# A change to a kernel

A Trainium2 kernel in raw Bass. Each change is traced through the code before it is run; then its result is given, and at the end why.

## The inputs

From the reference program:

~~~python
D_MODEL = 1024
BATCH = 1
SEQ = 128
DEPTH = 1
DEC_BATCH = 1
DEC_SEQ = 256
PAST_LEN = 128
GRID_W = 64
D_SSM = 512
SSM_GROUP = 16
N_SSM_GROUPS = D_SSM // SSM_GROUP
SSM_STATE = 64
N_DIR = 2
D_GMLP = D_MODEL - D_SSM
GMLP_HEADS = 4
GMLP_HEAD_DIM = D_GMLP // GMLP_HEADS
CHUNK = 128
D_MIX = D_SSM + D_GMLP
D_IN = D_SSM + 2 * D_GMLP
N_EXPERTS = 16
N_EXPERT_GROUPS = 4
EXPERTS_PER_GROUP = N_EXPERTS // N_EXPERT_GROUPS
TOP_K = 2
D_EXPERT = 512
N_MOD = 6
EPS = 1e-6
DT_MIN = 1e-3
DT_MAX = 1e-1
kernel_name = "hybrid_s5_gmlp_grouped_moe_diffusion_step"
~~~

The reference program's inputs, by name, type and shape:

~~~text
x_prompt: float32 [1, 128, 1024]
x_sample: float32 [1, 256, 1024]
c: float32 [1, 1024]
state_ssm_re: float32 [1, 1, 2, 32, 64]
state_ssm_im: float32 [1, 1, 2, 32, 64]
c_ctx: float32 [1024]
norm1_w: float32 [1, 1024]
norm2_w: float32 [1, 1024]
w_mod: float32 [1, 1024, 6144]
b_mod: float32 [1, 6144]
w_in: float32 [1, 1024, 1536]
ssm_a_re: float32 [1, 2, 32, 64]
ssm_a_im: float32 [1, 2, 32, 64]
ssm_log_dt: float32 [1, 2, 32]
ssm_b_re: float32 [1, 2, 32, 64, 16]
ssm_b_im: float32 [1, 2, 32, 64, 16]
ssm_c_re: float32 [1, 2, 32, 16, 64]
ssm_c_im: float32 [1, 2, 32, 16, 64]
ssm_d: float32 [1, 512]
w_glu: float32 [1, 512, 512]
gmlp_ln_w: float32 [1, 512]
gmlp_ln_b: float32 [1, 512]
gmlp_w_s: float32 [1, 4, 128, 128]
gmlp_b_s: float32 [1, 4, 128]
w_out: float32 [1, 1024, 1024]
router_w: float32 [1024, 16]
router_b: float32 [16]
w_gate: float32 [1, 16, 1024, 512]
w_up: float32 [1, 16, 1024, 512]
w_down: float32 [1, 16, 512, 1024]
final_norm_w: float32 [1024]
~~~

## The kernel

This version passes the check below. Parts that the changes do not touch are left out, as marked.

~~~python
from contextlib import ExitStack
import concourse.bass as bass
from concourse import mybir
F32 = mybir.dt.float32
I32 = mybir.dt.int32
U32 = mybir.dt.uint32
ALU = mybir.AluOpType
ACT = mybir.ActivationFunctionType
AX = mybir.AxisListType
P = 128
D = 1024
KD = D // P
DS = 512
NT = 3
CH = 4
NC = 97
TOK = NC * CH
T0 = [0, 132, 260]
GP = 16
Q = 2 * GP
ROWS = 98
LAT = 33
HEADS = 4
# ... lines 24 to 27 left out
UNIT = 4096
# ... lines 29 to 31 left out
class Steps:
# ... lines 33 to 38 left out
    def settle(self, n=None):
        self.eng.wait_ge(self.sem, self.n if n is None else n)
def build(nc, io):
    ctx = ExitStack()
    with ctx:
        sems = {}
        def S(name):
            if name not in sems:
                sems[name] = ctx.enter_context(nc.semaphore(name))
            return sems[name]
        arena = ctx.enter_context(nc.sbuf_tensor("arena", [P, 9 * UNIT + 16128], F32))
# ... lines 50 to 54 left out
        bank = [psum[:, i, :] for i in range(8)]
        def view(off, *dims):
            n = 1
            for x in dims:
                n *= x
            v = arena[:, off:off + n]
            if len(dims) == 2:
                v = v.rearrange("p (a b) -> p a b", a=dims[0])
            if len(dims) == 3:
                v = v.rearrange("p (a b c) -> p a b c", a=dims[0], b=dims[1])
            if len(dims) == 4:
                v = v.rearrange("p (a b c d) -> p a b c d", a=dims[0], b=dims[1], c=dims[2])
            return v
        def slot(s):
            return s * UNIT
        F = 9 * UNIT
        X = view(F, NT, D)
        h1T = view(F + 3072, KD, TOK)
        yT = h1T
        U = view(F + 6176, GP, NC)
        L = view(F + 7728, GP, P)
        wglu = view(F + 9776, 4, DS)
        ugT = view(F + 11824, HEADS, TOK)
# ... lines 78 to 88 stand in the diff
        prod1 = view(F + 10800, Q, 16)
        prod2 = view(F + 11312, Q, 16)
        Bt = view(slot(7), 2, Q, P)
        V = view(slot(5), 2 * ROWS, 32)
        prm = slot(6) + 2176
# ... lines 94 to 106 stand in the diff
        actT = view(F + 13312, 4, P)
        sg = view(F + 13824, 2, P)
# ... lines 109 to 111 left out
        def small(*dims):
            n = 1
            for x in dims:
                n *= x
            v = view(cur[0], *dims)
            cur[0] += n
            assert cur[0] <= F + 16128
            return v
# ... lines 120 to 128 stand in the diff
        pt1, pt2 = small(2, 2, GP), small(2, 2, GP)
        st = small(32)
# ... lines 131 to 142 left out
        arow = temp(P)
        adrow = temp(P)
        dtr = temp(4)
# ... lines 146 to 152 left out
        pwC = temp(2, 4, Q)
        s0c = small(2, Q)
# ... lines 155 to 160 stand in the diff
        w_out = io["w_out"][0].rearrange("(k p) n -> p k n", p=P)
        wg = io["w_gate"][0].rearrange("e (k p) n -> p e k n", p=P)
        wu = io["w_up"][0].rearrange("e (k p) n -> p e k n", p=P)
        wd = io["w_down"][0].rearrange("e (k p) n -> p e k n", p=P)
        def mod_half(m, h):
# ... lines 166 to 175 stand in the diff
            return U[32 * t:32 * t + 32, b:GP:4, :]
# ... lines 177 to 194 left out
        sig, sel, r1, r2, mk, oh1, oh2 = (rtemp(NT, NE) for _ in range(7))
# ... lines 196 to 223 stand in the diff
                        for f in FAM:
                            if name == "gate":
                                sp.wait_ge(S(f"act_done_{f}"), (e - (GROUPS - 1)) * 4)
                            if name == "down":
                                sp.wait_ge(S(f"evac_v_{f}"), (e - (GROUPS - 1)) + 1)
# ... lines 229 to 243 stand in the diff
                for g in range(GROUPS):
                    load(g, r * GROUPS + g)
            load(0, NE - 1)
            for f in FAM:
                sp.wait_ge(S(f"evac_v_{f}"), NE - 2 + 1)
            sp.dma_start(fnw, io["final_norm_w"].partition_broadcast(P)).then_inc(S("fnw_in"), 16)
            sp.wait_ge(S("states_copied"), 1)
            for ri, name in enumerate(("out_re", "out_im")):
                dst = io[name].rearrange("a b d (g t) n -> (a b d g) (t n)", t=2)
                sp.dma_start(dst, statesT[32 * ri:32 * ri + 32, :]).then_inc(S("out_done"), 16)
            for t in range(NT):
                sp.wait_ge(S("final_done"), t + 1)
                dst = io["out_p"][0] if t == 0 else io["out_s"][0, (t - 1) * P:t * P, :]
                sp.dma_start(dst, X[:, t, :]).then_inc(S("out_done"), 16)
            sp.wait_ge(S("out_done"), 16 * 5)
        @block.tensor
# ... lines 260 to 309 stand in the diff
                    pe.wait_ge(S("mod_a_copied"), 1)
                if k >= 2:
                    pe.wait_ge(S("h1_done"), k - 1)
# ... lines 313 to 319 left out
            pe.wait_ge(S("h1_done"), KD)
# ... lines 321 to 334 stand in the diff
                for ri in range(2):
                    for j in range(2):
                        q = 2 * n + j
# ... lines 338 to 352 stand in the diff
                    pe.wait_ge(S("ug_done"), t + 2)
                for k in range(KD):
# ... lines 355 to 369 stand in the diff
                b = (7, 5, 6)[t]
# ... lines 371 to 373 left out
                last.then_inc(S("spatial_ready"), 1)
            pe.wait_ge(S("lat_states"), 1)
            pe.wait_ge(S("ctx_states"), 1)
            pe.wait_ge(S("v_copied"), 16)
            for b in range(4):
                for c in range(4):
                    gp = 4 * c + b
                    out = bank[b][:, c * NC:(c + 1) * NC]
                    mm(out, L[:, gp, :], U[:, gp, :], start=True, stop=False)
                    for d in range(2):
                        for ri in range(2):
                            last = mm(out, CA[:, ri, d * GP + gp, :],
                                      V[:, d * ROWS + d:d * ROWS + d + NC, ri * GP + gp],
                                      start=False, stop=(d == 1 and ri == 1))
# ... lines 388 to 410 stand in the diff
                for k in range(4):
# ... lines 412 to 422 stand in the diff
                for k in range(KD):
# ... lines 424 to 426 left out
            for n in range(6):
                t, h = divmod(n, 2)
                pe.wait_ge(S("h2_done"), t + 1)
# ... lines 430 to 438 left out
            for t in range(NT):
                for k in range(KD):
# ... lines 441 to 453 stand in the diff
                mm(bank[5][:, t * NE:(t + 1) * NE], tri[:, :], mk[:, t, :], start=True, stop=(t == 0))
# ... lines 455 to 458 left out
            last.then_inc(S("ranks_ready"), 1)
# ... lines 460 to 467 stand in the diff
                    k = 4 * h + kk
# ... lines 469 to 489 left out
            def expert(e, g, round_):
# ... lines 491 to 507 left out
                for i, (f, before) in enumerate((("b", "a"), ("c", "b"))):
# ... lines 509 to 515 left out
                    with pe.Else():
                        pe.sem_inc(S(f"gu_ready_{f}"), 4)
                        pe.sem_inc(S(f"down_ready_{f}"), 2)
# ... lines 519 to 523 left out
        def _(act):
            A = nc.scalar.activation
            a = Steps(act, S("act_own"))
            for r0, src in ((0, io["c_ctx"].rearrange("(k p) -> k p", p=P)),
                            (8, io["c"][0].rearrange("(k p) -> k p", p=P)),
                            (16, io["norm1_w"][0].rearrange("(k p) -> k p", p=P)),
# ... lines 530 to 553 stand in the diff
            act.wait_ge(S("dt_in"), 32)
            A(dtr[0:64, 0:2], dtr[0:64, 0:2], ACT.Exp).then_inc(S("dt_ready"), 1)
            act.wait_ge(S("phase_done"), 1)
            A(tp[5][:, :], adcol[:, 0, :], ACT.Exp).then_inc(S("trig_done"), 1)
            A(sincos_out, sincos_in, ACT.Sin).then_inc(S("trig_done"), 1)
            act.wait_ge(S("small_copied"), 1)
            A(sil.rearrange("p k s -> p s k"), vecT[:, 0:16].rearrange("p (s k) -> p s k", s=2),
              ACT.Silu).then_inc(S("sil_ready"), 1)
# ... lines 562 to 565 left out
            A(st[:, 3:6], st[:, 0:3], ACT.Sqrt, bias=epsc[:, 0:1], scale=1.0 / D).then_inc(S("root_done"), 1)
# ... lines 567 to 594 stand in the diff
            act.wait_ge(S("spatial_ready"), 3)
            for b in range(4):
                act.wait_ge(S("y_ready"), b + 1)
# ... lines 598 to 601 left out
            for c in range(4):
                act.wait_ge(S("glu_ready"), c + 1)
                A(sgm[:, c, :], bank[c][:, 0:TOK], ACT.Sigmoid).then_inc(S("sgm_done"), 1)
            for t in range(NT):
# ... lines 606 to 608 left out
                A(st[:, 3 + t:4 + t], st[:, t:t + 1], ACT.Sqrt, bias=epsc[:, 0:1],
                  scale=1.0 / D).then_inc(S("root2_done"), 1)
# ... lines 611 to 657 left out
            for t in range(NT):
# ... lines 659 to 661 left out
                A(st[:, 3 + t:4 + t], st[:, t:t + 1], ACT.Sqrt, bias=epsc[:, 0:1],
                  scale=1.0 / D).then_inc(S("root3_done"), 1)
        @block.vector
        def _(dve):
            V_ = nc.vector
            d = Steps(dve, S("dve_own"))
            def v(ins):
                d(ins)
                d.settle()
            tt, ts, stt, cp = V_.tensor_tensor, V_.tensor_scalar, V_.scalar_tensor_tensor, V_.tensor_copy
# ... lines 672 to 674 left out
            tt(adrow[0:64, :].rearrange("q (t n) -> q t n", t=2), arow[0:64, :].rearrange("q (t n) -> q t n", t=2),
               dtr[0:64, 0:2].unsqueeze(2).broadcast_to([64, 2, 64]), ALU.mult).then_inc(S("adt_done"), 1)
            dve.wait_ge(S("vec_ready"), 1)
            cp(vecT[:, 0:96], bank[7][:, 0:96]).then_inc(S("small_copied"), 1)
# ... lines 679 to 682 left out
            dve.sem_inc(S("small_copied"), 1)
# ... lines 684 to 690 left out
            v(ts(rq, r, PI / 2, None, ALU.add))
# ... lines 692 to 705 stand in the diff
            d(V_.memset(pw[:, 0, 0, :], 1.0))
# ... lines 707 to 744 left out
            def halves(o, in0, in1, op):
# ... lines 746 to 757 stand in the diff
                    halves(BB[o][:, :, 32 * t:32 * t + 32], prod1, prod2, op)
                    d.settle()
            for g in range(2):
                part = slice(64 * g, 64 * g + 64)
# ... lines 762 to 792 stand in the diff
                halves(CA[:, 0, :, 32 * t:32 * t + 32], prod1, prod2, ALU.subtract)
# ... lines 794 to 801 left out
            dve.sem_inc(S("params_done"), 1)
            dve.wait_ge(S("unit_used"), 5)
            for b in range(2, 4):
# ... lines 805 to 820 stand in the diff
            d(cp(V[:, LAT, :].rearrange("p (i g) -> p i g", i=2), s0c[:, :, 0:GP]))
            v(cp(V[:, 2 * ROWS - 1, :].rearrange("p (i g) -> p i g", i=2), s0c[:, :, GP:Q]))
            dve.sem_inc(S("v_init"), 1)
# ... lines 824 to 837 left out
            dve.wait_ge(S("ln_in"), 48)
# ... lines 839 to 843 left out
            cp(st[:, 12:15], bv[:, 1, :]).then_inc(S("ln_var"), 1)
            dve.wait_ge(S("ln_root"), 1)
            v(V_.reciprocal(st[:, 20:23], st[:, 16:19]))
            for t in range(NT):
                v(ts(vn[:, t, :], vn[:, t, :], bnag[:, 2 * t:2 * t + 1], st[:, 20 + t:21 + t],
                     ALU.subtract, ALU.mult))
                v(tt(vn[:, t, :], vn[:, t, :], lnw[:, :], ALU.mult))
# ... lines 851 to 862 stand in the diff
                v(tt(o, bank[(7, 5, 6)[t]][:, :].rearrange("p (a b) -> p a b", a=4), bsr, ALU.add))
                tt(o, o, ugT[:, :, T0[t]:T0[t] + P], ALU.mult).then_inc(S("yg_done"), 1)
            dve.wait_ge(S("ctx_states"), 1)
            d(cp(fin[:, :, 0:GP], V[:, LAT - 1, :].rearrange("p (i g) -> p i g", i=2)))
# ... lines 867 to 893 stand in the diff
            dve.wait_ge(S("exp_done"), 1)
# ... lines 895 to 937 left out
            dve.sem_inc(S("int_done"), 1)
            v(tt(r1, bank[5][:, 0:NT * NE].rearrange("p (t e) -> p t e", t=NT),
                 inc.unsqueeze(1).broadcast_to([P, NT, NE]), ALU.add))
            for o, c in ((oh1, 0), (oh2, 3)):
                v(tt(o, o, r1, ALU.mult))
# ... lines 943 to 953 stand in the diff
                cp(hTs[:, 4 * h:4 * h + 4, t * P:(t + 1) * P],
                   bank[n % 4][:, :].rearrange("p (a b) -> p a b", a=4)).then_inc(S("hs_copied_v"), 1)
            for f in FAM:
                dve.sem_inc(S(f"evac_v_{f}"), 1)
            def one_pass(f, e):
# ... lines 959 to 967 left out
                cp(ystage[:, 512:D], bank[5][:, :]).then_inc(S(f"evac_v_{f}"), 1)
            def expert(e):
                one_pass("a", e)
                for i, f in enumerate("bc"):
# ... lines 972 to 974 left out
                    with dve.Else():
                        dve.sem_inc(S(f"act_done_{f}"), 4)
# ... lines 977 to 982 stand in the diff
                v(ts(y0, y0, wts[:, t:t + 1], None, ALU.mult))
                v(stt(y0, y1, wts[:, 3 + t:4 + t], y0, ALU.mult, ALU.add))
                v(tt(y0, y0, g2rows[:, min(t, 1), :], ALU.mult))
                tt(X[:, t, :], X[:, t, :], y0, ALU.add).then_inc(S("x2_done"), 1)
# ... lines 987 to 993 left out
        def _(pool):
            G = nc.gpsimd
            p = Steps(pool, S("pool_own"))
# ... lines 997 to 1012 stand in the diff
            for s in range(32):
# ... lines 1014 to 1024 left out
            pool.wait_ge(S("yg_done"), 3)
            pool.dma_start(router_w, io["router_w"].rearrange("(k p) n -> p k n", p=P)).then_inc(S("rw_in"), 16)
            pool.dma_start(rbrow, io["router_b"].partition_broadcast(P)).then_inc(S("rw_in"), 16)
# ... lines 1028 to 1032 left out
            G.tensor_copy(desc[:, :], desc_i).then_inc(S("tri_done"), 1)
# ... lines 1034 to 1056 left out
def kernel(**inputs):
# ... lines 1058 to 1061 left out
    arrays, io = {}, {}
    for name in IN_NAMES:
        a = np.ascontiguousarray(inputs[name])
        arrays[f"in_{name}"] = a
        io[name] = nc.dram_tensor(f"in_{name}", a.shape, mybir.dt.from_np(a.dtype), kind="ExternalInput").ap()
    for name, shape in OUTS:
        io[name] = nc.dram_tensor(name, shape, F32, kind="ExternalOutput").ap()
# ... lines 1069 to 1071 left out
~~~

## The check

Each version is built for the chip and then run in the instruction-level simulator with its race detector on. The run must end, and the outputs must be finite and agree with the reference within bounds. A version can fail by a data race, a semaphore race, a deadlock, NaN or inf, wrong values, a read of memory that it has not written, or a refusal by the build. The simulator fills memory that was never written with NaN and refuses most reads of bytes that still belong to an earlier tile. The race detector takes semaphore waits and drains, with what follows from them, as order. Queue order serves between TensorE's matmuls and transposes, except in the row-tile case below; on another engine it does not order a compute instruction's write after an earlier compute instruction's read, whatever the distance. It also counts as data races, when nothing orders them, two engines on one PSUM bank and 32-partition quadrant, reads included; two matmuls from different row tiles of one tiling mode into one bank and quadrant; and two Pool instructions in which different Q7 cores both read or both write the same 16 partitions, the cores being counted from each operand's start partition. A wait on an engine's compute instruction covers its earlier compute instructions. Most reads of SBUF or PSUM bytes last written under another tensor's name are refused, padding included.

## Change 1, to the kernel above

~~~diff
--- before.py
+++ after.py
@@ -78,11 +78,11 @@
         vn = view(F + 13376, NT, DS)
         gT = view(F + 13376, 4, TOK)
         xn = view(F + 11824, NT, D)
-        BT = view(slot(3), 2, Q, 16)
-        Bb = view(slot(3) + 1024, 2, Q, 16)
-        Cbd = view(slot(4), 2, Q, 32)
+        BT = view(slot(7), 2, Q, 16)
+        Bb = view(slot(7) + 1024, 2, Q, 16)
+        Cbd = view(slot(8) + 2048, 2, Q, 32)
         CA = view(slot(3), 2, Q, P)
-        BB = [view(slot(5), Q, P), view(F + 3072, Q, P)]
+        BB = [view(slot(5), Q, P), view(slot(2), Q, P)]
         rawB = arena[0:64, slot(6):slot(6) + 2048]
         rawC = arena[0:64, F + 7728:F + 7728 + 2048]
         CT = view(F + 9776, 2, Q, 16)
@@ -94,13 +94,15 @@
         lnw = view(prm, DS)
         lnb = view(prm + 512, DS)
         bsr = view(prm + 1024, HEADS, P)
-        wsraw = view(slot(0), HEADS, P)
-        wsT = view(slot(0) + 512, HEADS, P)
+        wsraw = view(slot(2), HEADS, P)
+        wsT = view(slot(2) + 512, HEADS, P)
         wout = [view(slot(7), KD, 512), view(slot(8), KD, 512)]
-        rows = view(slot(3), 3, 2, D)
+        g1rows = view(F + 6176, 2, D)
+        abrows = view(F + 9776, 2, 2, D)
+        modrows = arena[0:96, F + 8736:F + 8864]
         g2rows = view(F + 10240, 2, D)
-        h2 = view(slot(5), NT, D)
-        h2T = view(slot(6), KD, NT * P)
+        h2 = view(slot(6), NT, D)
+        h2T = view(F + 3072, KD, NT * P)
         hsr = view(slot(7), 6, D)
         hTs = view(F + 3072, KD, SORTED)
         ystage = view(F + 12288, D)
@@ -120,9 +122,8 @@
         ident = small(P)
         vecT = small(P)
         sil = small(KD, 2)
-        modT = small(48, 2)
-        aff1 = small(KD, 2)
-        aff2 = small(KD, 2)
+        modT = small(6, 2, KD)
+        aff1 = small(2, KD)
         Tre = small(2, 2, GP)
         Tim = small(2, 2, GP)
         dt1, dt2 = small(2, 2, GP), small(2, 2, GP)
@@ -155,6 +156,7 @@
         statesT = small(P)
         vrows = view(slot(6) + 2048, P)
         hsd = nc.dram_tensor("sorted_tokens", (SORTED, D), F32, kind="Internal").ap()
+        modd = nc.dram_tensor("modulation_rows", (6, 2, D), F32, kind="Internal").ap()
         ysd = nc.dram_tensor("sorted_outputs", (SORTED, D), F32, kind="Internal").ap()
         w_mod = io["w_mod"][0].rearrange("(k p) n -> p k n", p=P)
         w_in = io["w_in"][0].rearrange("(k p) n -> p k n", p=P)
@@ -166,10 +168,9 @@
             return ("mod", 2 * m + h, w_mod[:, :, m * D + h * 512:m * D + h * 512 + 512])
         def in_part(n):
             return ("in", n, w_in[:, :, n * 512:n * 512 + 512])
-        units = [mod_half(0, 0), mod_half(0, 1), mod_half(1, 0), mod_half(1, 1), in_part(0),
-                 mod_half(2, 0), mod_half(2, 1), in_part(1), mod_half(3, 0), mod_half(3, 1),
-                 in_part(2), mod_half(4, 0), mod_half(4, 1), mod_half(5, 0), mod_half(5, 1)]
-        RING = 3
+        units = [mod_half(0, 0), mod_half(0, 1), mod_half(1, 0), mod_half(1, 1), in_part(0), in_part(1), in_part(2)] \
+            + [mod_half(m, h) for m in range(2, 6) for h in range(2)]
+        RING = 2
         GROUPS = 3
         EROUNDS = NE // GROUPS
         def chunk_dst(t, b):
@@ -196,28 +197,43 @@
         g1, g2, g3, g4 = (rtemp(NT, 4) for _ in range(4))
         q1, q2, q3 = rtemp(4), rtemp(4), rtemp(4)
         desc_i = rtemp(NE).bitcast(I32)
-        sgm = view(slot(5), 4, TOK)
-        xtmp = view(slot(5) + 3072, 512)
+        sgm = view(slot(6), 4, TOK)
+        xtmp = view(F + 6176 + 2048, 512)
         FAM = "abc"
         block = ctx.enter_context(nc.Block())
         @block.sync
         def _(sp):
-            for i, (_, _, src) in enumerate(units):
+            def prologue_unit(i):
                 if i >= RING:
                     sp.wait_ge(S("unit_used"), i - RING + 1)
-                sp.dma_start(view(slot(i % RING), KD, 512), src).then_inc(S(f"unit_in{i % RING}"), 16)
-                if i == 9:
-                    sp.wait_ge(S("params_done"), 1)
-                    sp.dma_start(wglu, io["w_glu"][0].rearrange("(k p) n -> p k n", p=P)
-                                 ).then_inc(S("wglu_in"), 16)
-                    sp.dma_start(lnw, io["gmlp_ln_w"][0].partition_broadcast(P)).then_inc(S("ln_in"), 16)
-                    sp.dma_start(lnb, io["gmlp_ln_b"][0].partition_broadcast(P)).then_inc(S("ln_in"), 16)
-                    sp.dma_start(bsr, io["gmlp_b_s"][0].partition_broadcast(P)).then_inc(S("ln_in"), 16)
-            sp.wait_ge(S("unit_used"), 13)
+                sp.dma_start(view(slot(i % RING), KD, 512), units[i][2]).then_inc(S(f"unit_in{i % RING}"), 16)
+            sp.wait_ge(S("vec_in"), 5 * 16)
+            prologue_unit(0)
+            for i, name in enumerate(("ssm_b_re", "ssm_b_im")):
+                sp.dma_start(rawB[32 * i:32 * i + 32, :],
+                             io[name][0].rearrange("d (g t) n h -> (d g) (t n h)", t=2)).then_inc(S("b_in"), 16)
+            prologue_unit(1)
+            for i, name in enumerate(("ssm_c_re", "ssm_c_im")):
+                for g in range(2):
+                    sp.dma_start(rawC[32 * i:32 * i + 32, :].rearrange("q (h t n) -> q t h n", h=16, t=2)[:, g],
+                                 io[name][0].rearrange("d (g t) h n -> (d g) t h n", t=2)[:, g]
+                                 ).then_inc(S("c_in"), 16)
+            for i in range(2, 7):
+                prologue_unit(i)
+            sp.wait_ge(S("params_done"), 1)
+            sp.dma_start(wglu, io["w_glu"][0].rearrange("(k p) n -> p k n", p=P)).then_inc(S("wglu_in"), 16)
+            sp.dma_start(lnw, io["gmlp_ln_w"][0].partition_broadcast(P)).then_inc(S("ln_in"), 16)
+            sp.dma_start(lnb, io["gmlp_ln_b"][0].partition_broadcast(P)).then_inc(S("ln_in"), 16)
+            sp.dma_start(bsr, io["gmlp_b_s"][0].partition_broadcast(P)).then_inc(S("ln_in"), 16)
+            sp.wait_ge(S("bt_ready"), 16)
             sp.dma_start(wsraw, io["gmlp_w_s"][0].rearrange("h p q -> p h q")).then_inc(S("ws_in"), 16)
+            prologue_unit(7)
+            prologue_unit(8)
             sp.wait_ge(S("v_ready"), 16)
             for h in range(2):
                 sp.dma_start(wout[h], w_out[:, :, h * 512:h * 512 + 512]).then_inc(S("wout_in"), 16)
+            for i in range(9, 15):
+                prologue_unit(i)
             def load(g, e):
                 for name, dst, w in zip(("gate", "up", "down"), eunits(g), (wg, wu, wd)):
                     if not isinstance(e, int) or e >= GROUPS:
@@ -229,15 +245,27 @@
                     src = w[:, e, :, :] if isinstance(e, int) else \
                         w[:, bass.ds(e, 1), :, :].rearrange("p o k n -> p (o k) n")
                     sp.dma_start(dst, src).then_inc(S(f"{name}_in{g}"), 16)
+            sp.wait_ge(S("mod_rows_out"), 1)
+            sp.dma_start(modd.rearrange("m s (k p) -> (m s k) p", p=P), modrows).then_inc(S("modd_in"), 16)
+            sp.wait_ge(S("modd_in"), 16)
+            sp.wait_ge(S("y_ready"), 4)
+            sp.dma_start(g1rows.rearrange("p a b -> p (a b)"),
+                         modd[2].rearrange("s d -> (s d)").partition_broadcast(P)).then_inc(S("g1_in"), 16)
+            sp.wait_ge(S("states_copied"), 1)
+            load(1, 1)
+            sp.wait_ge(S("yt_done"), 4)
+            for i, m in enumerate((4, 3)):
+                sp.dma_start(abrows[:, i].rearrange("p a b -> p (a b)"),
+                             modd[m].rearrange("s d -> (s d)").partition_broadcast(P)).then_inc(S("ab_in"), 16)
             sp.wait_ge(S("unit_used"), 15)
-            sp.wait_ge(S("spatial_ready"), 3)
             load(0, 0)
             for t in range(6):
                 if t == 0:
                     sp.wait_ge(S("tok_sent"), 16 * 7)
                 sp.dma_start(hsr[:, t, :], hsd[t * P:(t + 1) * P, :]).then_inc(S(f"hs_in{t}"), 16)
-            load(1, 1)
             sp.wait_ge(S("hs_ready"), 12)
+            sp.dma_start(g2rows.rearrange("p a b -> p (a b)"),
+                         modd[5].rearrange("s d -> (s d)").partition_broadcast(P)).then_inc(S("g2_in"), 16)
             sp.wait_ge(S("routed"), 1)
             load(2, 2)
             with sp.Fori(1, EROUNDS) as r:
@@ -260,50 +288,39 @@
         def _(pe):
             mm, tr = nc.tensor.matmul, nc.tensor.transpose
             pe.wait_ge(S("ident_ready"), 1)
-            pe.wait_ge(S("vec_in"), 9 * 16)
+            pe.wait_ge(S("vec_in"), 5 * 16)
+            pe.wait_ge(S("d_in"), 4 * 16)
             tr(bank[7][:, 0:96], vrows[0:96, :], ident[0:96, 0:96]).then_inc(S("vec_ready"), 1)
             pe.wait_ge(S("a_in"), 4 * 16)
             tr(bank[6][:, 0:P], arow[:, :], ident[:, :])
             pe.wait_ge(S("adt_done"), 1)
             tr(bank[6][:, P:P + 64], adrow[0:64, :], ident[0:64, 0:64]).then_inc(S("acol_ready"), 1)
+            def unit_wait(i):
+                pe.wait_ge(S(f"unit_in{i % RING}"), 16 * (i // RING + 1))
+                return view(slot(i % RING), KD, 512)
+            def modulation(i, b):
+                w = unit_wait(i)
+                m, half = divmod(units[i][1], 2)
+                for kk in range(4):
+                    o = bank[b][:, 16 * m:16 * m + 16].rearrange("p (s k) -> p k s", s=2)[:, 4 * half + kk, :]
+                    for k in range(KD):
+                        last = mm(o, w[:, k, kk * P:(kk + 1) * P], sil[:, k, :], start=(k == 0), stop=(k == KD - 1))
+                return last
+            pe.wait_ge(S("sil_ready"), 1)
+            for i in range(2):
+                modulation(i, 5).then_inc(S("unit_used"), 1)
             pe.wait_ge(S("b_in"), 32)
             for h in range(16):
                 last = tr(bank[h // 8][:, (h % 8) * 64:(h % 8) * 64 + 64],
                           rawB.rearrange("q (n h) -> q h n", h=16)[:, h, :], ident[0:64, 0:64])
             last.then_inc(S("bt_raw_ready"), 1)
+            modulation(2, 5).then_inc(S("unit_used"), 1)
             pe.wait_ge(S("c_in"), 64)
             for h in range(16):
                 last = tr(bank[2 + h // 8][:, (h % 8) * 64:(h % 8) * 64 + 64],
                           rawC[:, h * P:(h + 1) * P], ident[0:64, 0:64])
             last.then_inc(S("ct_raw_ready"), 1)
-            def unit_wait(i):
-                pe.wait_ge(S(f"unit_in{i % RING}"), 16 * (i // RING + 1))
-                return view(slot(i % RING), KD, 512)
-            def modulation(i, b, base):
-                w = unit_wait(i)
-                col = 8 * units[i][1] - base
-                for kk in range(4):
-                    for k in range(KD):
-                        last = mm(bank[b][:, col + 2 * kk:col + 2 * kk + 2], w[:, k, kk * P:(kk + 1) * P],
-                                  sil[:, k, :], start=(k == 0), stop=(k == KD - 1))
-                return last
-            pe.wait_ge(S("sil_ready"), 1)
-            for i in range(4):
-                modulation(i, 5, 0).then_inc(S("unit_used"), 1)
-            pe.wait_ge(S("bb_done"), 1)
-            pe.wait_ge(S("small_copied"), 2)
-            for q in range(Q):
-                out = bank[6 + q // 16][:, (q % 16) * 32:(q % 16) * 32 + 32]
-                mm(out, BB[0][:, q, :], Cbd[:, 0, q, :], start=True, stop=False)
-                last = mm(out, BB[1][:, q, :], Cbd[:, 1, q, :], start=False, stop=True)
-            last.then_inc(S("lk_ready"), 1)
-            for n in range(16):
-                if n >= 4:
-                    pe.wait_ge(S("bt_copied"), n - 3)
-                for j in range(4):
-                    ri, q = divmod(4 * n + j, Q)
-                    last = tr(bank[n % 4][:, j * P:(j + 1) * P], BB[ri][:, q, :], ident[:, :])
-                last.then_inc(S("bt_ready"), 1)
+            modulation(3, 5).then_inc(S("unit_used"), 1)
             pe.wait_ge(S("xn_done"), 3)
             for k in range(KD):
                 if k == 1:
@@ -321,14 +338,26 @@
             pe.wait_ge(S("gap_done"), 1)
             w = unit_wait(4)
             for c in range(4):
-                pe.wait_ge(S("bt_copied"), 13 + c)
+                pe.wait_ge(S("raw_copied"), 2)
                 last = z_columns(w, c, bank[c][:, 0:TOK])
             last.then_inc(S("unit_used"), 1)
-            pe.wait_ge(S("lk_copied"), 1)
-            modulation(5, 6, 32).then_inc(S("unit_used"), 1)
-            modulation(6, 6, 32).then_inc(S("unit_used"), 1)
+            pe.wait_ge(S("bb_done"), 1)
+            pe.wait_ge(S("small_copied"), 2)
+            for q in range(Q):
+                out = bank[6 + q // 16][:, (q % 16) * 32:(q % 16) * 32 + 32]
+                mm(out, BB[0][:, q, :], Cbd[:, 0, q, :], start=True, stop=False)
+                last = mm(out, BB[1][:, q, :], Cbd[:, 1, q, :], start=False, stop=True)
+            last.then_inc(S("lk_ready"), 1)
             pe.wait_ge(S("u_done_a"), 1)
             pe.wait_ge(S("u_done_v"), 1)
+            for n in range(16):
+                if n >= 4:
+                    pe.wait_ge(S("bt_copied"), n - 3)
+                for j in range(4):
+                    ri, q = divmod(4 * n + j, Q)
+                    last = tr(bank[n % 4][:, j * P:(j + 1) * P], BB[ri][:, q, :], ident[:, :])
+                last.then_inc(S("bt_ready"), 1)
+            pe.wait_ge(S("bt_copied"), 16)
             for n in range(16):
                 if n >= 4:
                     pe.wait_ge(S("v_copied"), n - 3)
@@ -338,15 +367,14 @@
                         c = (2 * ri + j) * NC
                         last = mm(bank[n % 4][:, c:c + NC], Bt[:, ri, q, :], U[:, q % GP, :], start=True, stop=True)
                 last.then_inc(S("v_ready"), 1)
-            w = unit_wait(7)
+            w = unit_wait(5)
             for c in range(4):
                 if c >= 2:
                     pe.wait_ge(S("ug_done"), c - 1)
                 last = z_columns(w, c, bank[4 + c % 2][:, 0:TOK])
                 last.then_inc(S("zu_ready") if c < 3 else S("unit_used"), 1)
-            modulation(8, 6, 32).then_inc(S("unit_used"), 1)
-            modulation(9, 6, 32).then_inc(S("unit_used"), 1)
-            w = unit_wait(10)
+            w = unit_wait(6)
+            pe.wait_ge(S("lk_copied"), 1)
             for t in range(NT):
                 b = (7, 4, 5)[t]
                 if t > 0:
@@ -355,15 +383,12 @@
                     last = mm(bank[b][:, :], h1T[:, k, T0[t]:T0[t] + P], w[:, k, :],
                               start=(k == 0), stop=(k == KD - 1))
                 last.then_inc(S("zv_ready") if t < 2 else S("unit_used"), 1)
-            for i in range(11, 15):
-                modulation(i, 6, 32).then_inc(S("unit_used"), 1)
             pe.wait_ge(S("ws_in"), 16)
             pe.wait_ge(S("vg_done"), 2)
             for h in range(HEADS):
                 last = tr(bank[4][:, h * P:(h + 1) * P], wsraw[:, h, :], ident[:, :])
             last.then_inc(S("ws_ready"), 1)
             pe.wait_ge(S("ws_copied"), 1)
-            pe.wait_ge(S("mod_b_copied"), 1)
             pe.wait_ge(S("vg_done"), 3)
             for t in range(NT):
                 pe.wait_ge(S("vn_done"), t + 1)
@@ -388,23 +413,9 @@
                 last.then_inc(S("y_ready"), 1)
             pe.wait_ge(S("fin_done"), 1)
             tr(bank[4][0:64, 0:P], fin.rearrange("p a b -> p (a b)"), ident[:, :]).then_inc(S("states_ready"), 1)
-            def spread(n, col):
-                for half in range(2):
-                    i = 2 * n + half
-                    for kk in range(4):
-                        last = mm(bank[4 + i % 4][:, kk * P:(kk + 1) * P],
-                                  col[:, 4 * half + kk:4 * half + kk + 1].broadcast_to([P, P]), ident[:, :],
-                                  start=True, stop=True)
-                    last.then_inc(S("spread_ready"), 1)
-            pe.wait_ge(S("aff2_done"), 1)
             pe.wait_ge(S("yg_done"), 3)
-            pe.wait_ge(S("states_copied"), 1)
-            cols = [aff2[:, :, s] for s in range(2)] + [modT[:, 24:32, s] for s in range(2)] \
-                + [modT[:, 16:24, s] for s in range(2)]
-            for n, col in enumerate(cols):
-                if n >= 2:
-                    pe.wait_ge(S("spread_copied"), 2 * n - 2)
-                spread(n, col)
+            for i in range(7, 11):
+                modulation(i, 5).then_inc(S("unit_used"), 1)
             pe.wait_ge(S("wglu_in"), 16)
             pe.wait_ge(S("g_done"), 16)
             for c in range(4):
@@ -412,11 +423,17 @@
                     last = mm(bank[c][:, 0:TOK], wglu[:, k, c * P:(c + 1) * P], gT[:, k, :],
                               start=(k == 0), stop=(k == 3))
                 last.then_inc(S("glu_ready"), 1)
+            for i in range(11, 15):
+                modulation(i, 5).then_inc(S("unit_used"), 1)
+            pe.wait_ge(S("mod_b_done"), 1)
+            tr(bank[7][0:96, 0:P], modT.rearrange("p m s k -> p (m s k)"), ident[:, :]).then_inc(S("mod_rows_ready"), 1)
             pe.wait_ge(S("yt_done"), 4)
             pe.wait_ge(S("wout_in"), 32)
             for n in range(6):
                 if n == 0:
-                    pe.wait_ge(S("spread_copied"), 12)
+                    pe.wait_ge(S("yg_done"), 3)
+                    pe.wait_ge(S("states_copied"), 1)
+                    pe.wait_ge(S("mod_rows_out"), 1)
                 if n >= 4:
                     pe.wait_ge(S("x1_done"), n - 3)
                 t, h = divmod(n, 2)
@@ -441,13 +458,6 @@
                     last = mm(bank[4][:, t * NE:(t + 1) * NE], h2T[:, k, t * P:(t + 1) * P], router_w[:, k, :],
                               start=(k == 0), stop=(k == KD - 1))
             last.then_inc(S("logits_ready"), 1)
-            for n in range(4):
-                col = modT[:, 40:48, n // 2]
-                for kk in range(4):
-                    last = mm(bank[(6, 7, 2, 3)[n]][:, kk * P:(kk + 1) * P],
-                              col[:, 4 * (n % 2) + kk:4 * (n % 2) + kk + 1].broadcast_to([P, P]), ident[:, :],
-                              start=True, stop=True)
-                last.then_inc(S("g2_ready"), 1)
             pe.wait_ge(S("mk_done"), 1)
             pe.wait_ge(S("tri_done"), 1)
             for t in range(NT):
@@ -460,8 +470,6 @@
             for n in range(12):
                 t, h = divmod(n, 2)
                 pe.wait_ge(S(f"hs_in{t}"), 16)
-                if n == 2:
-                    pe.wait_ge(S("g2_copied"), 4)
                 if n >= 4:
                     pe.wait_ge(S("hs_copied_a") if n % 2 == 0 else S("hs_copied_v"), (n - 4) // 2 + 1)
                 for kk in range(4):
@@ -530,24 +538,6 @@
                             (24, io["norm2_w"][0].rearrange("(k p) -> k p", p=P)),
                             (32, io["b_mod"][0].rearrange("(k p) -> k p", p=P))):
                 act.dma_start(vrows[r0:r0 + src.shape[0], :], src).then_inc(S("vec_in"), 16)
-            for t in range(CH):
-                act.dma_start(vrows[80:96, 32 * t:32 * t + 32],
-                              io["ssm_d"][0].rearrange("(g h) -> g h", h=32)).then_inc(S("vec_in"), 16)
-            for i in range(2):
-                act.dma_start(dtr[32 * i:32 * i + 32, 0:2],
-                              io["ssm_log_dt"][0].rearrange("d (g t) -> (d g) t", t=2)).then_inc(S("dt_in"), 16)
-            for i, name in enumerate(("ssm_a_re", "ssm_a_im", "state_ssm_re", "state_ssm_im")):
-                src = io[name][0] if i < 2 else io[name][0, 0]
-                act.dma_start(arow[32 * i:32 * i + 32, :],
-                              src.rearrange("d (g t) n -> (d g) (t n)", t=2)).then_inc(S("a_in"), 16)
-            for i, name in enumerate(("ssm_b_re", "ssm_b_im")):
-                act.dma_start(rawB[32 * i:32 * i + 32, :],
-                              io[name][0].rearrange("d (g t) n h -> (d g) (t n h)", t=2)).then_inc(S("b_in"), 16)
-            for i, name in enumerate(("ssm_c_re", "ssm_c_im")):
-                for g in range(2):
-                    act.dma_start(rawC[32 * i:32 * i + 32, :].rearrange("q (h t n) -> q t h n", h=16, t=2)[:, g],
-                                  io[name][0].rearrange("d (g t) h n -> (d g) t h n", t=2)[:, g]
-                                  ).then_inc(S("c_in"), 16)
             for t in range(NT):
                 src = io["x_prompt"][0] if t == 0 else io["x_sample"][0, (t - 1) * P:t * P, :]
                 act.dma_start(X[:, t, :], src).then_inc(S("x_in"), 16)
@@ -567,28 +557,39 @@
             act.wait_ge(S("rstd_done"), 1)
             for t in range(NT):
                 A(xn[:, t, :], X[:, t, :], ACT.Copy, scale=st[:, 6 + t:7 + t]).then_inc(S("xn_done"), 1)
-            for n in range(16):
-                act.wait_ge(S("bt_ready"), n + 1)
-                ri, q = divmod(4 * n, Q)
-                A(Bt[:, ri, q:q + 4, :], bank[n % 4][:, :].rearrange("p (a b) -> p a b", a=4),
-                  ACT.Copy).then_inc(S("bt_copied"), 1)
             act.wait_ge(S("aff1_done"), 1)
             for k in range(KD):
                 act.wait_ge(S("xt_ready"), k + 1)
                 b = bank[4 + k % 2]
-                A(h1T[:, k, 0:P], b[:, 0:P], ACT.Identity, bias=modT[:, k, 0:1], scale=aff1[:, k, 0:1])
-                A(h1T[:, k, T0[1]:TOK], b[:, T0[1]:TOK], ACT.Identity, bias=modT[:, k, 1:2],
-                  scale=aff1[:, k, 1:2]).then_inc(S("h1_done"), 1)
+                A(h1T[:, k, 0:P], b[:, 0:P], ACT.Identity, bias=modT[:, 0, 0, k:k + 1], scale=aff1[:, 0, k:k + 1])
+                A(h1T[:, k, T0[1]:TOK], b[:, T0[1]:TOK], ACT.Identity, bias=modT[:, 0, 1, k:k + 1],
+                  scale=aff1[:, 1, k:k + 1]).then_inc(S("h1_done"), 1)
             act.wait_ge(S("unit_used"), 5)
             for b in range(2):
                 for t in range(CH):
                     last = A(chunk_dst(t, b), chunk_src(t, b), ACT.Copy)
             last.then_inc(S("u_done_a"), 1)
+            act.wait_ge(S("lk_ready"), 1)
+            for to in range(CH):
+                for ti in range(CH):
+                    o = L[32 * ti:32 * ti + 32, :, 32 * to:32 * to + 32]
+                    b, s = (6, ti + 3 - to) if ti <= to else (7, ti - to)
+                    last = A(o, bank[b][32 * s:32 * s + 32, :].rearrange("p (a b) -> p a b", a=GP), ACT.Copy)
+            last.then_inc(S("l_gathered"), 1)
+            Vr = V.rearrange("p (d r) (i g) -> p d i g r", d=2, i=2)
+            for n in range(16):
+                act.wait_ge(S("v_ready"), n + 1)
+                dr, g0 = (2 * n) // GP, (2 * n) % GP
+                for ri in range(2):
+                    last = A(Vr[:, dr, ri, g0:g0 + 2, 1 - dr:1 - dr + NC],
+                             bank[n % 4][:, 2 * ri * NC:2 * ri * NC + 2 * NC].rearrange("p (g j) -> p g j", g=2),
+                             ACT.Copy)
+                last.then_inc(S("v_copied"), 1)
             for c in range(4):
-                act.wait_ge(S("zu_ready") if c < 3 else S("unit_used"), c + 1 if c < 3 else 8)
+                act.wait_ge(S("zu_ready") if c < 3 else S("unit_used"), c + 1 if c < 3 else 6)
                 A(ugT[:, c, :], bank[4 + c % 2][:, 0:TOK], ACT.Gelu_apprx_tanh).then_inc(S("ug_done"), 1)
             for t in range(NT):
-                act.wait_ge(S("zv_ready") if t < 2 else S("unit_used"), t + 1 if t < 2 else 11)
+                act.wait_ge(S("zv_ready") if t < 2 else S("unit_used"), t + 1 if t < 2 else 7)
                 A(vn[:, t, :], bank[(7, 4, 5)[t]][:, :], ACT.Gelu_apprx_tanh).then_inc(S("vg_done"), 1)
             act.wait_ge(S("ln_var"), 1)
             A(st[:, 16:19], st[:, 12:15], ACT.Sqrt, bias=epsc[:, 0:1]).then_inc(S("ln_root"), 1)
@@ -692,14 +693,6 @@
             v(ts(k, rq, PI, -2 * PI, ALU.is_gt, ALU.mult))
             v(tt(rq, rq, k, ALU.add))
             ts(sincos_in, sincos_in, lim, -lim, ALU.min, ALU.max).then_inc(S("phase_done"), 1)
-            dve.wait_ge(S("bt_raw_ready"), 1)
-            for i in range(2):
-                d(cp(BT.rearrange("p r q h -> p h (r q)")[:, 8 * i:8 * i + 8, :],
-                     bank[i][:, :].rearrange("p (h q) -> p h q", h=8)))
-            dve.wait_ge(S("ct_raw_ready"), 1)
-            for i in range(2):
-                d(cp(CT.rearrange("p r q h -> p h (r q)")[:, 8 * i:8 * i + 8, :],
-                     bank[2 + i][:, :].rearrange("p (h q) -> p h q", h=8)))
             dve.wait_ge(S("root_done"), 1)
             V_.reciprocal(st[:, 6:9], st[:, 3:6]).then_inc(S("rstd_done"), 1)
             dve.wait_ge(S("trig_done"), 2)
@@ -746,12 +739,31 @@
                 for g in range(2):
                     part = slice(64 * g, 64 * g + 64)
                     d(tt(o[part, :, 16 * g:16 * g + 16], in0[part], in1[part], op))
+            dve.wait_ge(S("bt_raw_ready"), 1)
+            for i in range(2):
+                d(cp(BT.rearrange("p r q h -> p h (r q)")[:, 8 * i:8 * i + 8, :],
+                     bank[i][:, :].rearrange("p (h q) -> p h q", h=8)))
+            d.settle()
             for o, x, y, op in ((0, 0, 1, ALU.subtract), (1, 1, 0, ALU.add)):
                 d(tt(prod1, BT[:, x], over_h(fr), ALU.mult))
                 v(tt(prod2, BT[:, y], over_h(fi), ALU.mult))
                 v(tt(Bb[:, o], prod1, prod2, op))
             dve.wait_ge(S("zeros_done"), 1)
             for t in range(CH):
+                if t == 1:
+                    dve.wait_ge(S("ct_raw_ready"), 1)
+                    for i in range(2):
+                        cp(CT.rearrange("p r q h -> p h (r q)")[:, 8 * i:8 * i + 8, :],
+                             bank[2 + i][:, :].rearrange("p (h q) -> p h q", h=8)).then_inc(S("raw_copied"), 1)
+                    dve.wait_ge(S("raw_copied"), 2)
+                if t == 2:
+                    dve.wait_ge(S("unit_used"), 4)
+                    v(tt(modT[:, 0:2], bank[5][:, 0:32].rearrange("p (m s k) -> p m s k", m=2, s=2),
+                         vecT[:, 32:48].rearrange("p (m k) -> p m k", m=2).unsqueeze(2).broadcast_to([P, 2, 2, KD]),
+                         ALU.add))
+                    dve.sem_inc(S("mod_a_copied"), 1)
+                    stt(aff1, modT[:, 1], 1.0, vecT[:, 16:24].unsqueeze(1).broadcast_to([P, 2, KD]),
+                        ALU.add, ALU.mult).then_inc(S("aff1_done"), 1)
                 for o, x, y, op in ((0, 0, 1, ALU.subtract), (1, 1, 0, ALU.add)):
                     d(tt(prod1, Bb[:, x], over_h(pwB[:, 0, t, :]), ALU.mult))
                     v(tt(prod2, Bb[:, y], over_h(pwB[:, 1, t, :]), ALU.mult))
@@ -762,31 +774,6 @@
                 d(cp(Cbd[part, 0, :, 16 * g:16 * g + 16], CT[part, 0]))
                 v(ts(Cbd[part, 1, :, 16 * g:16 * g + 16], CT[part, 1], -1.0, None, ALU.mult))
             dve.sem_inc(S("bb_done"), 1)
-            dve.wait_ge(S("unit_used"), 4)
-            v(tt(modT[:, 0:16, :], bank[5][:, 0:32].rearrange("p (a b) -> p a b", b=2),
-                 vecT[:, 32:48].unsqueeze(2).broadcast_to([P, 16, 2]), ALU.add))
-            dve.sem_inc(S("mod_a_copied"), 1)
-            stt(aff1, modT[:, 8:16, :], 1.0, vecT[:, 16:24].unsqueeze(2).broadcast_to([P, KD, 2]),
-                ALU.add, ALU.mult).then_inc(S("aff1_done"), 1)
-            dve.wait_ge(S("lk_ready"), 1)
-            for to in range(CH):
-                for ti in range(CH):
-                    o = L[32 * ti:32 * ti + 32, :, 32 * to:32 * to + 32]
-                    if ti <= to:
-                        s = ti + 3 - to
-                        d(cp(o, bank[6][32 * s:32 * s + 32, :].rearrange("p (a b) -> p a b", a=GP)))
-                    else:
-                        s = ti - to
-                        d(cp(o, bank[7][32 * s:32 * s + 32, :].rearrange("p (a b) -> p a b", a=GP)))
-            d.settle()
-            for t in range(CH):
-                o = L[32 * t:32 * t + 32, :, 32 * t:32 * t + 32]
-                d(tt(o, o, bank[7][0:32, :].rearrange("p (a b) -> p a b", a=GP), ALU.add))
-            d.settle()
-            dve.sem_inc(S("lk_copied"), 1)
-            for gp in range(GP):
-                d(stt(L[:, gp, :], ident[:, :], vecT[:, 80 + gp:81 + gp], L[:, gp, :], ALU.mult, ALU.add))
-            dve.wait_ge(S("ca_zero"), 1)
             for t in range(CH):
                 d(tt(prod1, CT[:, 0], over_h(pwC[:, 0, t, :]), ALU.mult))
                 v(tt(prod2, CT[:, 1], over_h(pwC[:, 1, t, :]), ALU.mult))
@@ -805,16 +792,19 @@
                 for t in range(CH):
                     last = cp(chunk_dst(t, b), chunk_src(t, b))
             last.then_inc(S("u_done_v"), 1)
-            Vr = V.rearrange("p (d r) (i g) -> p d i g r", d=2, i=2)
             for n in range(16):
-                dve.wait_ge(S("v_ready"), n + 1)
-                dr, g0 = (2 * n) // GP, (2 * n) % GP
-                for ri in range(2):
-                    last = cp(Vr[:, dr, ri, g0:g0 + 2, 1 - dr:1 - dr + NC],
-                              bank[n % 4][:, 2 * ri * NC:2 * ri * NC + 2 * NC].rearrange("p (g j) -> p g j", g=2))
-                    if ri == 0:
-                        d(last)
-                last.then_inc(S("v_copied"), 1)
+                dve.wait_ge(S("bt_ready"), n + 1)
+                ri, q = divmod(4 * n, Q)
+                cp(Bt[:, ri, q:q + 4, :], bank[n % 4][:, :].rearrange("p (a b) -> p a b", a=4)
+                   ).then_inc(S("bt_copied"), 1)
+            dve.wait_ge(S("l_gathered"), 1)
+            for t in range(CH):
+                o = L[32 * t:32 * t + 32, :, 32 * t:32 * t + 32]
+                d(tt(o, o, bank[7][0:32, :].rearrange("p (a b) -> p a b", a=GP), ALU.add))
+            d.settle()
+            dve.sem_inc(S("lk_copied"), 1)
+            for gp in range(GP):
+                d(stt(L[:, gp, :], ident[:, :], vecT[:, 80 + gp:81 + gp], L[:, gp, :], ALU.mult, ALU.add))
             dve.wait_ge(S("v_copied"), 16)
             d.settle()
             d(V_.memset(V[:, 0, :], 0.0))
@@ -851,12 +841,6 @@
                 tt(vn[:, t, :], vn[:, t, :], lnb[:, :], ALU.add).then_inc(S("vn_done"), 1)
             dve.wait_ge(S("ws_ready"), 1)
             cp(wsT.rearrange("p a b -> p (a b)"), bank[4][:, :]).then_inc(S("ws_copied"), 1)
-            dve.wait_ge(S("unit_used"), 15)
-            v(tt(modT[:, 16:48, :], bank[6][:, 0:64].rearrange("p (a b) -> p a b", b=2),
-                 vecT[:, 48:80].unsqueeze(2).broadcast_to([P, 32, 2]), ALU.add))
-            dve.sem_inc(S("mod_b_copied"), 1)
-            stt(aff2, modT[:, 32:40, :], 1.0, vecT[:, 24:32].unsqueeze(2).broadcast_to([P, KD, 2]),
-                ALU.add, ALU.mult).then_inc(S("aff2_done"), 1)
             for t in range(NT):
                 dve.wait_ge(S("spatial_ready"), t + 1)
                 o = yT[:, 4:8, T0[t]:T0[t] + P]
@@ -867,27 +851,32 @@
             cp(fin[:, :, GP:Q], V[:, ROWS, :].rearrange("p (i g) -> p i g", i=2)).then_inc(S("fin_done"), 1)
             dve.wait_ge(S("states_ready"), 1)
             cp(statesT[0:64, :], bank[4][0:64, 0:P]).then_inc(S("states_copied"), 1)
-            dve.wait_ge(S("y_ready"), 4)
-            for n in range(12):
-                dve.wait_ge(S("spread_ready"), n + 1)
-                cp(rows[:, n // 4, (n // 2) % 2, (n % 2) * 512:(n % 2) * 512 + 512],
-                   bank[4 + n % 4][:, :]).then_inc(S("spread_copied"), 1)
             for c in range(4):
                 dve.wait_ge(S("sgm_done"), c + 1)
                 tt(yT[:, c, :], gT[:, c, :], sgm[:, c, :], ALU.mult).then_inc(S("yt_done"), 1)
+            dve.wait_ge(S("unit_used"), 15)
+            for q in range(2):
+                v(tt(modT[:, 2:6].rearrange("p m s k -> p s m k")[:, q], bank[5][:, 32:96].rearrange(
+                    "p (m s k) -> p s m k", m=4, s=2)[:, q], vecT[:, 48:80].rearrange("p (m k) -> p m k", m=4), ALU.add))
+            stt(modT[:, 4], modT[:, 4], 1.0, vecT[:, 24:32].unsqueeze(1).broadcast_to([P, 2, KD]),
+                ALU.add, ALU.mult).then_inc(S("mod_b_done"), 1)
+            dve.wait_ge(S("mod_rows_ready"), 1)
+            cp(modrows, bank[7][0:96, 0:P]).then_inc(S("mod_rows_out"), 1)
+            dve.wait_ge(S("g1_in"), 16)
             for n in range(6):
                 t, h = divmod(n, 2)
                 c = slice(h * 512, h * 512 + 512)
                 dve.wait_ge(S("wo_ready"), n + 1)
-                v(tt(xtmp[:, :], bank[4 + n % 4][:, :], rows[:, 2, min(t, 1), c], ALU.mult))
+                v(tt(xtmp[:, :], bank[4 + n % 4][:, :], g1rows[:, min(t, 1), c], ALU.mult))
                 tt(X[:, t, c], X[:, t, c], xtmp[:, :], ALU.add).then_inc(S("x1_done"), 1)
                 if n < 5:
                     dve.wait_ge(S("x1_done"), n + 1)
+            dve.wait_ge(S("ab_in"), 32)
             for t in range(NT):
                 dve.wait_ge(S("root2_done"), t + 1)
                 v(V_.reciprocal(st[:, 6 + t:7 + t], st[:, 3 + t:4 + t]))
-                v(stt(h2[:, t, :], X[:, t, :], st[:, 6 + t:7 + t], rows[:, 0, min(t, 1), :], ALU.mult, ALU.mult))
-                tt(h2[:, t, :], h2[:, t, :], rows[:, 1, min(t, 1), :], ALU.add).then_inc(S("h2_done"), 1)
+                v(stt(h2[:, t, :], X[:, t, :], st[:, 6 + t:7 + t], abrows[:, 0, min(t, 1), :], ALU.mult, ALU.mult))
+                tt(h2[:, t, :], h2[:, t, :], abrows[:, 1, min(t, 1), :], ALU.add).then_inc(S("h2_done"), 1)
             flat = "p a b -> p (a b)"
             row16 = desc[:, :].unsqueeze(1).broadcast_to([P, NT, NE])
             row4 = desc[:, 12:16].unsqueeze(1).broadcast_to([P, NT, 4])
@@ -943,11 +932,6 @@
                 v(V_.tensor_reduce(q1[:, 0:NT], o, AX.X, ALU.add))
                 v(cp(pos_u[:, c:c + 3], q1[:, 0:NT]))
             dve.sem_inc(S("routed"), 1)
-            dve.wait_ge(S("glu_ready"), 4)
-            for n in range(4):
-                dve.wait_ge(S("g2_ready"), n + 1)
-                cp(g2rows[:, n // 2, (n % 2) * 512:(n % 2) * 512 + 512],
-                   bank[(6, 7, 2, 3)[n]][:, :]).then_inc(S("g2_copied"), 1)
             for n in range(1, 12, 2):
                 dve.wait_ge(S("hs_ready"), n + 1)
                 t, h = divmod(n, 2)
@@ -977,6 +961,7 @@
                         dve.sem_inc(S(f"evac_v_{f}"), 1)
             with dve.Fori(0, NE) as e:
                 expert(e)
+            dve.wait_ge(S("g2_in"), 16)
             for t in range(NT):
                 dve.wait_ge(S(f"picked_in{t}"), 32)
                 y0, y1 = picked[:, t, 0, :], picked[:, t, 1, :]
@@ -997,16 +982,24 @@
             def w(ins):
                 p(ins)
                 p.settle()
+            for i in range(2):
+                pool.dma_start(dtr[32 * i:32 * i + 32, 0:2],
+                               io["ssm_log_dt"][0].rearrange("d (g t) -> (d g) t", t=2)).then_inc(S("dt_in"), 16)
+            for i, name in enumerate(("ssm_a_re", "ssm_a_im", "state_ssm_re", "state_ssm_im")):
+                src = io[name][0] if i < 2 else io[name][0, 0]
+                pool.dma_start(arow[32 * i:32 * i + 32, :],
+                               src.rearrange("d (g t) n -> (d g) (t n)", t=2)).then_inc(S("a_in"), 16)
             w(G.memset(ident[:, :], 0.0))
             G.affine_select(out=ident[:, :], in_=ident[:, :], compare_op=ALU.not_equal, fill=1.0, base=0,
                             pattern=[[-1, P]], channel_multiplier=1).then_inc(S("ident_ready"), 1)
+            for t in range(CH):
+                pool.dma_start(vrows[80:96, 32 * t:32 * t + 32],
+                               io["ssm_d"][0].rearrange("(g h) -> g h", h=32)).then_inc(S("d_in"), 16)
             p(G.memset(BB[0], 0.0))
             p(G.memset(BB[1], 0.0))
-            w(G.memset(Cbd, 0.0))
+            p(G.memset(Cbd, 0.0))
+            w(G.memset(CA, 0.0))
             pool.sem_inc(S("zeros_done"), 1)
-            pool.wait_ge(S("lk_ready"), 1)
-            G.memset(CA, 0.0).then_inc(S("ca_zero"), 1)
-            pool.wait_ge(S("bt_ready"), 16)
             G.memset(h1T[:, :, P:T0[1]], 0.0).then_inc(S("gap_done"), 1)
             pool.wait_ge(S("x_in"), 48)
             pool.wait_ge(S("v_init"), 1)
~~~

### Trace

1. The hunks in order:
- Views: BT, Bb to slot 7; Cbd to slot 8+2048; BB[1] and wsraw/wsT to slot 2; `rows` becomes g1rows (F+6176), abrows (F+9776), modrows (F+8736); h2 to slot 6, h2T to F+3072.
- modT becomes (6, 2, KD), aff1 (2, KD), aff2 goes; DRAM `modd` is added.
- Units are reordered, RING 3 to 2; sgm to slot 6, xtmp to F+8224.
- SP: takes over the B and C loads; new order for units, wsraw, wout, modd, g1/ab/g2 rows and load(1,1).
- PE: modulation split around the transposes, bank 5 only; `spread` and g2 matmuls go; one transpose of modT into bank 7.
- ACT: loses DMAs and Bt copies, gains the L gather and V copies.
- DVE: the CT and mod_a work moves inside the BB loop; it gains Bt copies; modrows and new waits come in.
- Pool: takes dt, a and d DMAs; CA is zeroed at the start.

2. First counts. `vec_in` now has five DMAs: 5*16 = 80. `d_in` has 4, `dt_in` 2, `a_in` 4, matching 64, 32, 64. The vrows pieces are rows 0 to 79 from ACT and 80 to 95 from Pool, disjoint. B gives 32 and C 64. Closed.

3. Ring of two. Unit 2 waits `unit_used` 1, unit 6 waits 5, unit 7 waits 6, unit 14 waits 13. PE uses: units 0 to 3 give 4, unit 4 gives 5, unit 5 gives 6, unit 6 gives 7. ACT waits 6 for `ug` c=3 and 7 for `vn` t=2; both agree. Unit 5 is in slot 1 and PE waits 16*(5//2+1) = 48, the third DMA on `unit_in1`. Each reuse follows a PE completion, so no two DMAs on one such semaphore are in flight together.

4. Is there a cycle in the prologue? PE does modulation 0, 1, B transposes, modulation 2, C transposes, modulation 3, then waits `xn_done`. DVE signals `rstd_done` before waiting `bt_raw_ready`. At t=1 it needs `ct_raw_ready`, at t=2 `unit_used` 4; PE reaches both without DVE's later work. PE at k=1 waits `mod_a_copied`, given at t=2. Unit 4's z needs `raw_copied` 2, given at t=1, and `gap_done`, where Pool waits on no one. No cycle.

5. Banks here. B raw is in 0 and 1, C raw in 2 and 3. The z write to bank 0 waits `raw_copied` 2, and that covers the earlier DVE reads of 0 and 1. Bank 5 holds columns 16m to 16m+15: m=0,1 in 0 to 31. PE's k=1 transpose into bank 5 waits `mod_a_copied`. Each `start=True` clears bits and not data, as the Trainium skill's PSUM page states, and the other groups in the bank are complete, so their sums survive.

6. Slots 7 and 8. Bt copy n=0 overwrites BT. BT and Bb were last read by settled DVE operations. Cbd and both BB tiles are read by the lk matmuls, ahead of the transposes on PE; DVE waits `bt_ready`, so Cbd is free. CA (slots 3, 4) is no longer shared with BT or Cbd; Pool zeroes it under `zeros_done`, which DVE waits before CA.

7. Swapped copying. PE waits `u_done_a` and `u_done_v` before transposing into 0 to 3, which ACT and DVE read. DVE then copies Bt; n>=4 waits `bt_copied` n-3 (n=15 waits 12), and all 16 are waited before the V matmuls. ACT gathers L from 6 and 7, then copies V; PE at n=4 waits `v_copied` 1. DVE adds bank 7 only after `l_gathered`, and PE reuses bank 7 only after `lk_copied`. DVE's wait for `v_copied` 16 needs ACT, and ACT needs no later DVE signal. No collision and no cycle.

8. V covers slot 5 and slot 6 up to 2176, over BB[0], rawB and vrows. ACT writes it after `v_ready`, behind the transposes of all three on PE. DVE's row memsets follow `v_copied` 16.

9. Slot 2: wsraw is loaded after `bt_ready` 16, so BB[1] is finished. wsT is read by the spatial matmuls. load(0, 0) lost its `spatial_ready` wait. Does that open a race? SP has already waited `y_ready` 4, and y comes after spatial on PE; closed.

10. Late modulation writes columns 32 to 95 of bank 5 after `yg_done` 3, which frees the spatial bank 5. glu uses 0 to 3 between. DVE waits `unit_used` 15; its two q passes take s=0 and s=1, each [P,4,8], adding b_mod for m=2..5, then modT[:,4] becomes (1+scale)*norm2. The mod_a operand has free dims 2, 2, 8; the Trainium skill's scalar-operand page calls the layout three 3-D patterns and the SBUF page keeps partitions out of the step pairs, so it fits. PE transposes [128, 96] into bank 7 after `mod_b_done`; bank 7's yg read is done.

11. DVE writes modrows (F+8736 to 8864, old L) after PE finished y. SP stores all 96 rows as (m s k) by p, waits `modd_in`, then broadcasts. Index 4 is scale and 3 shift, loaded to abrows 0 and 1; 2 is gate 1, 5 gate 2. DVE multiplies by 0 and adds 1: correct.

12. Row overlaps. g1rows F+6176 to 8224 and xtmp to 8736 lie on U and L, free after `y_ready` 4. abrows F+9776 to 13872 lie on wglu, ugT and part of gT. Their DMAs wait `yt_done` 4, whose chain covers glu matmuls and gT reads; PE had waited `yg_done` 3, so ugT is read too. g2rows (F+10240 to 12288) cover abrows; the DMA waits `hs_ready` 12, after PE saw every `h2_done`. DVE waits `g2_in` before use.

13. Slot 6: sgm (1552 words) replaces V rows; PE passed `fin_done` before glu, so V's last reads are over. h2 (3072 words) covers sgm and lnw/lnb; DVE waited `spatial_ready` and `wo_ready`, which follow `vn_done` and `yt_done` on PE.

14. h2T (F+3072 to 6144) lies on yT. Could a copy strike yT before the wo matmuls finish? DVE writes h2 only after all six `wo_ready` waits, and PE transposes after `h2_done`, so the copies come later. hTs then overlies h2T; the logits matmuls precede the hs transposes on PE, and both copiers follow `hs_ready`.

15. wo at n=0 waits `yg_done`, `states_copied`, `mod_rows_out`: banks 6, 4, and 5 with 7 are free. The hs transposes lose `g2_copied`; no g2 matmul is left to protect. The `glu_ready` wait in that DVE block only preceded g2 copies.

16. load(1,1) now comes after `states_copied`, so CA and V reads are over, with h2 and rows moved away. The definitions of `eunits`, `temp`, `rtemp`, the router buffers and the Square scratch are left out; their places against abrows, Cbd and slot 6 cannot be checked.

17. Weighing: no printed line gives a fault. The riskiest new access is the abrows DMA over wglu, ugT and gT, closed by `sp.wait_ge(S("yt_done"), 4)`; next is h2T over yT, closed by the six `wo_ready` waits. The left-out placements are the residual risk. The forecast is a pass.

Verdict before the run: it passes the check (chance of passing: 75 in 100).

### Result

The version passed the check.

## Why change 1 passed

A near version failed with a data race:

~~~text
RaceCondition: Single-core race (core 0)
WRITE(arena) without proper synchronization with prior op READ(arena) which is Pool instruction #157, but this WRITE is only synchronized with Pool instructions through #150.
Prior Instruction I-5361 :  PL TensorCopy wait:S[pool_own]>=136 out=[dt.float32@arena_set+27904:[[52992, 128], [1, 16]]] in=[dt.int32@arena_set+28316:[[52992, 128], [1, 16]]]  update:S[tri_done]++1
Current Instruction I-4801 : DVE TensorCopy wait:S[mod_rows_ready]>=1 out=[dt.float32@arena_set+28288:[[52992, 96], [1, 128]]] in=[dt.float32@psum_set+3584:[[4096, 96], [1, 128]]]  update:S[mod_rows_out]++1
~~~

From that version to this one:

~~~diff
--- before.py
+++ after.py
@@ -100,5 +100,5 @@
         g1rows = view(F + 6176, 2, D)
         abrows = view(F + 9776, 2, 2, D)
-        modrows = arena[0:96, slot(6) + 3712:slot(6) + 3840]
+        modrows = arena[0:96, F + 8736:F + 8864]
         g2rows = view(F + 10240, 2, D)
         h2 = view(slot(6), NT, D)
~~~

The easiest place to break was the scratch that holds the transposed modulation, written by `cp(modrows, bank[7][0:96, 0:P])`. The line that keeps it right is `modrows = arena[0:96, F + 8736:F + 8864]`, words 45600 to 45728 of the arena. That range lies inside `L` (F+7728 to F+9776). PE's y matmuls are the last printed readers of `L`, and they precede, in PE's order, the transpose that raises `mod_rows_ready`, for which DVE waits. It also starts where `xtmp` ends, at F+8736.

The near version placed it at `slot(6) + 3712`, words 28288 to 28416. The message names both accesses: DVE TensorCopy I-4801 writes at 28288, and Pool TensorCopy I-5361 reads 16 int32 words at 28316, inside that range, updating `tri_done`. This is `G.tensor_copy(desc[:, :], desc_i)`. The write was ordered only with Pool instructions through #150; the read is #157. Pool starts its router work after `yg_done` 3, and no printed wait puts DVE's write behind `tri_done`.

The rule comes from the message: one engine's write needs synchronization with another engine's earlier read of the same bytes. Moving the view removes the shared bytes and adds no wait.

The trace in hindsight. The forecast was right. Step 11 decided the exposed place: `modrows` is "old L" and is written "after PE finished y". The final ranking put the `abrows` DMA first, whereas the near run failed at `modrows`. Step 13 says h2 "covers sgm and lnw/lnb"; h2 ends at word 3072 of slot 6, while `lnb` spans 2688 to 3200, so it covers 384 of its 512 words. Step 12 says g2rows "cover abrows"; they lie inside it and cover 2048 of its 4096 words. Both are harmless. Step 16 rested on left-out lines: the places of the `temp` and `rtemp` buffers, `eunits` and the Square scratch. Step 14 also relied on h2T copies that are not printed. The pass settles those doubts for the simulator only; the chip was not run.

To carry over. When a change puts a new scratch view in a hand-laid arena, compare its word range with every temporary there and check that a wait orders its writer after each last reader, including another engine's router setup.
